# A change to a kernel

A Trainium2 kernel in Tile for eight cores. Each change is traced through the code before it is run; then its result is given, and at the end why.

## The inputs

From the reference program:

~~~python
D_MODEL = 1024
BATCH = 1
SEQ = 128
DEPTH = 2
DEC_BATCH = 1
DEC_SEQ = 512
PAST_LEN = 128
GRID_W = 64
CONV_W = 512
N_HEADS = 8
HEAD_DIM = 64
ATTN_W = N_HEADS * HEAD_DIM
POOL_W = 512
POOL_SIZES = (2, 4, 8, 16)
POOL_GROUP = POOL_W // len(POOL_SIZES)
N_BRANCH = 3
BRANCH_W = 512
WIN_H_MAX = 8
WIN_W = 16
Q_BLK_W = 16
K_BAND_W = Q_BLK_W + WIN_W
CTX_Q_BLOCK = 128
D_FF = 2816
CONV_K = 3
EPS = 1e-6
IN_W = 3 * CONV_W + 3 * ATTN_W + POOL_W + N_BRANCH * D_MODEL
kernel_name = "hybrid_diffusion_prefix_trunk_step"
F32 = jnp.float32
_drawn_inputs = setup_float32
def setup_float32(seed: int = 0) -> dict:
    key = jax.random.key(0)
    ks = jax.random.split(key, 24)
    nrm = jax.random.normal
    D = D_MODEL
    return {
        "x_prompt": nrm(ks[0], (BATCH, SEQ, D), F32),
        "x_sample": nrm(ks[1], (DEC_BATCH, DEC_SEQ, D), F32),
        "cache_kv": nrm(ks[2], (DEC_BATCH, DEPTH, 2, N_HEADS, PAST_LEN, HEAD_DIM), F32),
        "c": nrm(ks[3], (DEC_BATCH, D), F32),
        "c_ctx": nrm(ks[4], (D,), F32),
        "w_mod": nrm(ks[5], (DEPTH, D, 6 * D), F32) * (0.5 * D ** -0.5),
        "b_mod": nrm(ks[6], (DEPTH, 6 * D), F32) * 0.02,
        "g_norm1": 1.0 + 0.02 * nrm(ks[7], (DEPTH, D), F32),
        "g_norm2": 1.0 + 0.02 * nrm(ks[8], (DEPTH, D), F32),
        "w_in": nrm(ks[9], (DEPTH, D, IN_W), F32) * D ** -0.5,
        "conv_w": nrm(ks[10], (DEPTH, CONV_K, CONV_W), F32) * CONV_K ** -0.5,
        "rpb": nrm(ks[11], (DEPTH, N_HEADS, 2 * WIN_H_MAX - 1, 2 * WIN_W - 1), F32) * 0.1,
        "pool_w": nrm(ks[12], (DEPTH, len(POOL_SIZES), POOL_GROUP, POOL_GROUP), F32) * POOL_GROUP ** -0.5,
        "pool_scale": 1.0 + 0.02 * nrm(ks[13], (DEPTH, POOL_W), F32),
        "w_branch": nrm(ks[14], (DEPTH, N_BRANCH, BRANCH_W, D), F32) * BRANCH_W ** -0.5,
        "w_out": nrm(ks[15], (DEPTH, D, D), F32) * D ** -0.5,
        "ffn_w_up": nrm(ks[16], (DEPTH, D, 2 * D_FF), F32) * D ** -0.5,
        "ffn_conv": nrm(ks[17], (DEPTH, CONV_K, D_FF), F32) * CONV_K ** -0.5,
        "ffn_w_down": nrm(ks[18], (DEPTH, D_FF, D), F32) * D_FF ** -0.5,
        "g_final": 1.0 + 0.02 * nrm(ks[19], (D,), F32),
    }
def setup_float32(seed=0):
    import zlib
    import numpy as np
    out = dict(_drawn_inputs(seed))
    spreads = {}
    factors = {'cache_kv': 3.418,
     'g_norm1': 2.813,
     'g_norm2': 6.731,
     'rpb': 23.856,
     'pool_scale': 8.0,
     'g_final': 8.174}
    for name, (base, spread) in spreads.items():
        noise = np.random.default_rng([zlib.crc32(name.encode()), seed]).standard_normal(out[name].shape)
        drawn = base * np.exp(spread * noise) if base else spread * noise
        out[name] = __import__('jax').numpy.asarray(drawn.astype(out[name].dtype))
    for name, factor in factors.items():
        out[name] = (out[name] * factor).astype(out[name].dtype)
    return out
def setup_inputs():
    return {k: jnp.asarray(v).astype(jnp.bfloat16) for k, v in setup_float32(0).items()}
~~~

## The kernel

This version passes the check below. Parts that the changes do not touch are left out, as marked.

~~~python
import numpy as np
import ml_dtypes
import concourse.bass as bass
from concourse import mybir
ALL = ("core_a", "core_b", "hbm")
F32 = mybir.dt.float32
BF = mybir.dt.bfloat16
ACT = mybir.ActivationFunctionType
ALU = mybir.AluOpType
AX = mybir.AxisListType
G8 = [list(range(8))]
D = 1024
EPS = 1e-6
NEG = -1e30
def input_shard_spec():
    return {
        "cache_kv": (None, None, None, ALL, None, None),
        "c": (None, ALL),
        "c_ctx": (ALL,),
        "w_mod": (None, ALL, None),
        "g_norm2": (None, ALL),
        "g_final": (ALL,),
        "conv_w": (None, None, ALL),
        "rpb": (None, ALL, None, None),
        "w_branch": (None, None, None, ALL),
# ... lines 26 to 29 left out
def _pool_table():
    t = np.zeros((4, 128, 5, 144), np.float32)
    for g, w in enumerate((2, 4, 8, 16)):
        for N, tiles, base in ((512, 4, 0), (128, 1, 4)):
            for to in range(N):
                lo, hi = max(0, to - w // 2), min(N, to - w // 2 + w)
                for si in range(lo, hi):
                    i = si // 128
                    off = max(0, 128 * i - 8)
                    v = 1.0 / (hi - lo) - (1.0 if si == to else 0.0)
                    t[g, si - 128 * i, base + i, to - off] = v
    return t.astype(ml_dtypes.bfloat16)
def _mask_table():
    m = np.full((128, 3, 32), NEG, np.float32)
    for v, j in enumerate((0, 1, 3)):
        kb = min(max(j * 16 - 8, 0), 32)
        for q in range(128):
            qc = 16 * j + q % 16
            cs = min(max(qc - 8, 0), 48)
            for kk in range(32):
                if cs <= kb + kk < cs + 16:
                    m[q, v, kk] = 0.0
    return np.ascontiguousarray(m[::-1]).astype(ml_dtypes.bfloat16)
class Stream:
    pass
def kernel(tc, ins, outs):
    import contextlib
    nc = tc.nc
    V, A, T = nc.vector, nc.scalar, nc.tensor
    ET = mybir.EngineType
    pool_tab = nc.inline_tensor(_pool_table().reshape(4, 128, 720), name="pooltab")
    mask_tab = nc.inline_tensor(_mask_table().reshape(128, 96), name="masktab")
    ident_tab = nc.inline_tensor(np.eye(128, dtype=np.float32).astype(ml_dtypes.bfloat16), name="identtab")
    flip_tab = nc.inline_tensor(np.ascontiguousarray(np.eye(128, dtype=np.float32)[::-1]).astype(ml_dtypes.bfloat16), name="fliptab")
    rpb_pad = nc.dram_tensor("rpb_pad", [1024], BF)
    es = contextlib.ExitStack()
    with es:
        cp = es.enter_context(tc.sbuf_pool(name="const", bufs=1))
        wp = es.enter_context(tc.sbuf_pool(name="work", bufs=2))
        w1 = es.enter_context(tc.sbuf_pool(name="work1", bufs=1))
        xp = es.enter_context(tc.sbuf_pool(name="exch", bufs=1))
        pmm = es.enter_context(tc.psum_pool(name="pmm", bufs=5))
        pat = es.enter_context(tc.psum_pool(name="pat", bufs=3))
        es.enter_context(tc.manual_schedule(engines={ET.PE, ET.Activation, ET.DVE, ET.SP}))
        def psum_mm():
            return pmm.tile([128, 512], F32, name="mm")
        def psum_at():
            return pat.tile([128, 512], F32, name="at")
        def mm(out, lhsT, rhs, start, stop):
            return T.matmul(out, lhsT=lhsT, rhs=rhs, start=start, stop=stop, skip_group_check=True)
        AG = "R p f -> S p R f"
        sends = []
        def chain(i):
            if sends:
                tc.add_manual_dep(i, sends[-1].name, mybir.DependencyInfo(mybir.DependencyClass.NoSync, mybir.DependencyReason.DATA), reason="send order")
            sends.append(i)
        def exch(items, stream):
            with tc.collective(replica_groups=G8, shared_outs=[d for d, _, _ in items], sems=len(items), stream=stream) as cc:
                for k, (d, s, pat_) in enumerate(items):
                    sz = {"sizes": {"p": 16}} if "(p g)" in pat_ else {}
                    n = cc.remote_dma_broadcast_einops(d, s, remote_sem=cc.sems[k], repeat=pat_, **sz)
                    chain(nc.cur_bb.bb.instructions[-1])
                    cc.wait_inc(cc.sems[k], n, acquire=[d])
        flight = []
        def load(out, in_, depth=3, after=None):
            i = nc.sync.dma_start(out=out, in_=in_)
            dep = lambda o: tc.add_manual_dep(i.ins, o.ins.name, mybir.DependencyInfo(mybir.DependencyClass.Sync, mybir.DependencyReason.DATA), reason="pace")
            if len(flight) >= depth:
                dep(flight[-depth])
            if after is not None:
                dep(after)
            flight.append(i)
            return i
        cR = cp.tile([2, 128], BF, name="cR")
        A.dma_start(out=cR[0:1, :], in_=ins["c"][:, :])
        A.dma_start(out=cR[1:2, :], in_=ins["c_ctx"].rearrange("(o d) -> o d", o=1))
        ident = cp.tile([128, 128], BF, name="ident")
        A.dma_start(out=ident[:], in_=ident_tab[:, :])
        B2 = cp.tile([96, 128], BF, name="B2")
        A.dma_start(out=B2[:], in_=ins["b_mod"].rearrange("l (j d) -> (l j) d", d=128))
        R = cp.tile([64, 128], BF, name="R")
        V.memset(R[:], 0.0)
        A.dma_start(out=R[0:8, :], in_=ins["g_norm1"][0].rearrange("(k p) -> k p", p=128))
        wmod = [cp.tile([128, 48, 128], BF, name="wmod") for l in range(1)] * 2
        def load_wmod(l, q, **kw):
            return load(wmod[l][:, 8 * q:8 * q + 8, :].rearrange("p j d -> p (j d)"), ins["w_mod"][l][:, 1024 * q:1024 * q + 1024], **kw)
        for q in range(2):
            load_wmod(0, q, depth=4)
        S, P = Stream(), Stream()
        xn = xp.tile([128, 5, 1024], BF, name="xall", offset=0)
        for t in range(4):
            load(xn[:, t, :], ins["x_sample"][0, t * 128:(t + 1) * 128, :], depth=4)
        load(xn[:, 4, :], ins["x_prompt"][0], depth=4)
        pid = nc.sync.partition_id()
        flip = cp.tile([128, 128], BF, name="flip")
        rp1 = cp.tile([1, 1024], BF, name="rp1")
        V.memset(rp1[:], 0.0)
        nc.sync.dma_start(out=rp1[:, 32:32 + 930], in_=ins["rpb"].rearrange("l o r c -> o (l r c)"))
        def load_small():
            nc.sync.dma_start(out=R[9:11, :], in_=ins["g_norm2"][:, :])
            nc.sync.dma_start(out=R[11:12, :], in_=ins["g_final"].rearrange("(o d) -> o d", o=1))
            fc = ins["ffn_conv"].rearrange("l t d -> (l t) d")
            for m in range(3):
                w = 128 if m < 2 else 96
                nc.sync.dma_start(out=R[12 + 6 * m:18 + 6 * m, :w], in_=fc[:, m * 128:m * 128 + w])
            nc.sync.dma_start(out=R[30:38, :], in_=ins["pool_scale"].rearrange("l (g e) -> (l g) e", g=4))
            nc.sync.dma_start(out=R[38:44, :64], in_=ins["conv_w"].rearrange("l t d -> (l t) d"))
            nc.sync.dma_start(out=R[8:9, :], in_=ins["g_norm1"][1:2, bass.ds(pid * 128, 128)])
        G1F, G1O, G2O, GFO, FCV, PSC, CVW = 0, 8, 9, 11, 12, 30, 38
        for st, n, i, nm in ((S, 512, 0, "S"), (P, 128, 1, "P")):
            st.n, st.i, st.nm, st.nt = n, i, nm, n // 128
            st.h = cp.tile([128, 8, n], BF, name="h" + nm)
            st.u = [cp.tile([128, n + 2], BF, name="u%d" % m + nm) for m in range(3)]
            for t in st.u:
                nc.gpsimd.memset(t[:, 0:1], 0.0)
                nc.gpsimd.memset(t[:, n + 1:n + 2], 0.0)
            st.hm = cp.tile([64, n + 2], BF, name="hm" + nm)
            nc.gpsimd.memset(st.hm[:, 0:1], 0.0)
            nc.gpsimd.memset(st.hm[:, n + 1:n + 2], 0.0)
        wmf = wmod[0][:].rearrange("p j d -> p (j d)")
        xgs = [{k: wmf[:, o_:o_ + 8 * w_].rearrange("p (r f) -> p r f", r=8) for k, o_, w_ in (("A", 0, 256), ("B", 2048, 256), ("P", 4096, 128))},
               {k: cp.tile([128, 8, w_], BF, name="xg" + k)[:] for k, w_ in (("A", 258), ("B", 254), ("P", 128))}]
        ones = cp.tile([128, 128], BF, name="ones")
        V.memset(ones[:], 1.0)
        win, wbr, wout, wup, wdn, wp2, wb2, ckv, wbp, E, bmt = [], [], [], [], [], [], [], [], [], [], []
        for l in range(2):
            win.append(cp.tile([128, 8, 832], BF, name="win%d" % l))
            wbr.append(cp.tile([128, 2, 4, 128], BF, name="wbr%d" % l))
            wout.append(cp.tile([128, 8, 128], BF, name="wout%d" % l))
            wup.append(cp.tile([128, 8, 2, 352], BF, name="wup%d" % l))
            wdn.append(cp.tile([128, 8, 3, 128], BF, name="wdn%d" % l))
            wp2.append(wp2[0] if l else w1.tile([128, 4, 128], BF, name="wp2"))
            wb2.append(wb2[0] if l else w1.tile([128, 4, 128], BF, name="wb2"))
            ckv.append(cp.tile([128, 2, 64], BF, name="ckv%d" % l))
            wbp.append(cp.tile([128, 8, 128], BF, name="wbp%d" % l))
            E.append(cp.tile([128, 8, 48], BF, name="E%d" % l))
            bmt.append([cp.tile([128, 8, 32], BF, name="bm%d%d" % (l, v)) for v in range(3)])
        def load_win(l, secs, **kw):
            wi = ins["w_in"][l].rearrange("(k p) c -> p k c", p=128)
            for s in secs:
                if s < 7:
                    off = {0: 256, 3: 320, 1: 0, 4: 64, 2: 128, 5: 192, 6: 384}[s]
                    load(win[l][:, :, off:off + 64], wi[:, :, bass.ds(pid * 64 + s * 512, 64)], **kw)
                else:
                    b = s - 7
                    load(win[l][:, :, 448 + b * 128:576 + b * 128], wi[:, :, bass.ds(pid * 128 + 3584 + b * 1024, 128)], **kw)
                kw.pop("after", None)
        def load_ckv(l):
            load(ckv[l][:], ins["cache_kv"][0, l, :, 0, :, :].rearrange("v p d -> p v d"))
        def load_branch(l, **kw):
            wb = ins["w_branch"][l]
            load(wp2[l][:], ins["pool_w"][l].rearrange("g c e -> c g e"), **kw)
            load(wb2[l][:], wb[2].rearrange("(g e) c -> e g c", g=4))
            for b in range(2):
                load(wbr[l][:, b, :, :], wb[b].rearrange("(q g) c -> q g c", g=4))
        def load_out(l, **kw):
            load(wout[l][:], ins["w_out"][l].rearrange("(k p) c -> p k c", p=128), **kw)
        def load_up(l, **kw):
            wu = ins["ffn_w_up"][l].rearrange("(k p) (h c) -> p k h c", p=128, h=2)
            for kk in range(4):
                for h in range(2):
                    load(wup[l][:, 2 * kk:2 * kk + 2, h, :], wu[:, 2 * kk:2 * kk + 2, h, bass.ds(pid * 352, 352)], **kw)
                    kw.pop("after", None)
        def load_dn(l, **kw):
            wd = ins["ffn_w_down"][l].rearrange("(r q) c -> q r c", r=8)
            for m in range(3):
                w = 128 if m < 2 else 96
                load(wdn[l][:w, :, m, :], wd[m * 128:m * 128 + w, :, :], **kw)
                kw.pop("after", None)
        load_win(0, (1, 4, 2, 5, 0, 3), depth=4)
        nc.sync.dma_start(out=rpb_pad[:].rearrange("(o f) -> o f", o=1), in_=rp1[:])
        load_win(0, (6, 9), depth=4)
        mtab = cp.tile([128, 3, 32], BF, name="mtab")
        nc.sync.dma_start(out=mtab[:].rearrange("p a b -> p (a b)"), in_=mask_tab[:, :])
        def load_E(l):
            base = 32 + l * 465
            for r in range(8):
                src = bass.AP(rpb_pad, base + r * 31 - 16, [[1, 16], [31, 8], [1, 48]])
                nc.sync.dma_start(out=E[l][16 * r:16 * r + 16, :, :], in_=src)
        nc.sync.dma_start(out=flip[:], in_=flip_tab[:, :])
        load_E(0)
        btab = cp.tile([128, 5, 144], BF, name="btab")
        pidh = nc.sync.snap(pid // 2)
        load(btab[:].rearrange("p a b -> p (a b)"), pool_tab[bass.ds(pidh, 1), :, :].rearrange("o p f -> (o p) f"))
        load_ckv(0)
        load_win(0, (7,), depth=4)
        load_small()
        load_win(0, (8,), depth=4)
        for q in range(2, 6):
            load_wmod(0, q, depth=4)
        xo = win[1][:].rearrange("p k c -> p (k c)")[:, 0:640].rearrange("p (t d) -> p t d", t=5)
        load(xo[:, 0:4, :], ins["x_sample"][0, :, bass.ds(pid * 128, 128)].rearrange("(t p) d -> p t d", p=128))
        load(xo[:, 4, :], ins["x_prompt"][0, :, bass.ds(pid * 128, 128)])
        load_branch(0)
        load_out(0)
        pc = psum_at()
        pcb = pc[:].bitcast(BF)
        T.transpose(pcb[:, 0:2], cR[:, :], ident[0:2, 0:2])
        cf = cp.tile([128, 2], F32, name="cf")
        V.tensor_copy(cf[:], pcb[:, 0:2])
        cth = cp.tile([128, 2], F32, name="cth")
        A.activation(cth[:], cf[:], ACT.Tanh, scale=0.5)
        V.tensor_scalar(cth[:], cth[:], 1.0, 0.5, ALU.add, ALU.mult)
        cT = cp.tile([128, 2], BF, name="cT")
        V.tensor_tensor(cT[:], cth[:], cf[:], ALU.mult)
        C = cp.tile([128, 64], F32, name="C")
        bT = cp.tile([128, 96], F32, name="bT")
        msum, mod, av, gtv, shb, mg8 = [], [], [], [], [], []
        for l in range(2):
            msum.append(cp.tile([128, 6, 8, 2], F32, name="msum%d" % l))
            mod.append(cp.tile([128, 6, 2], F32, name="mod%d" % l))
            av.append(cp.tile([128, 2, 2], F32, name="av%d" % l))
            gtv.append(cp.tile([128, 2], F32, name="gtv%d" % l))
            shb.append(cp.tile([128, 2, 8, 2], BF, name="shb%d" % l))
            mg8.append(mg8[0] if l else [cp.tile([128, 8, 32], F32, name="mg8a"), cp.tile([128, 8, 64], F32, name="mg8b")])
        pidv = nc.vector.partition_id()
        def mods_send(l, q):
            ps = psum_at()
            lo, hi = (0, 16) if q == 0 else (16, 48)
            for jk in range(lo, hi):
                mm(ps[:, 2 * (jk - lo):2 * (jk - lo) + 2], wmod[l][:, jk, :], cT[:], True, True)
            w = 2 * (hi - lo)
            mp = w1.tile([128, w], F32, name="mp%d" % q)
            V.tensor_copy(mp[:], ps[:, 0:w])
            exch([(mg8[l][q][:], mp[:], AG)], "M")
        def mods_recv(l, q):
            lo, hi = (0, 16) if q == 0 else (16, 48)
            ms = msum[l][:].rearrange("p j k s -> p (j k s)")[:, 2 * lo:2 * hi]
            V.tensor_reduce(ms, mg8[l][q][:].rearrange("p r c -> p c r"), axis=AX.X, op=ALU.add)
            mj = msum[l][:].rearrange("p j k s -> p (j k) s")[:, lo:hi, :]
            V.tensor_tensor(mj, mj, bT[:, 48 * l + lo:48 * l + hi].unsqueeze(2).broadcast_to([128, hi - lo, 2]), ALU.add)
        def mods_own(l):
            V.tensor_copy(mod[l][:].unsqueeze(2), msum[l][:, :, bass.ds(pidv, 1), :])
            for i in range(2):
                g = C[:, G1O:G1O + 1] if i == 0 else C[:, G2O + l:G2O + l + 1]
                if (l, i) != (0, 0):
                    V.tensor_scalar(av[l][:, i, :], mod[l][:, 1 + 3 * i, :], 1.0, g, ALU.add, ALU.mult)
                    V.tensor_copy(shb[l][:, i, :, :], msum[l][:, 3 * i, :, :])
            V.tensor_scalar(gtv[l][:], mod[l][:, 2, :], 0.5, None, ALU.mult)
        bias = [[cp.tile([128, 6, 2], F32, name="bias%d%d" % (l, i)) for i in range(2)] for l in range(2)]
        hb = [cp.tile([128, 3, 2], F32, name="hb%d" % l) for l in range(2)]
        nc.gpsimd.memset(bias[0][0][:], 0.0)
        nc.gpsimd.memset(hb[0][:], 0.0)
        def make_bias(l, i):
            ps = psum_at()
# ... lines 275 to 288 left out
            else:
                pv = ps[:, 0:12].rearrange("p (h t s) -> p h t s", h=2, t=3)
                bv = b[:].rearrange("p (h t) s -> p h t s", h=2)
                V.tensor_copy(bv[:, :, 0:2, :], pv[:, :, 0:2, :])
                V.tensor_copy(bv[:96, :, 2, :], pv[:96, :, 2, :])
        def make_pool_w(l, between):
            pt_ = psum_at()
            ptb_ = pt_[:].bitcast(BF)
            for g in range(4):
                T.transpose(ptb_[:, g * 128:(g + 1) * 128], wp2[l][:, g, :], ident[:])
            pwT = w1.tile([128, 8, 2, 64], BF, name="pwT")
            for g in range(4):
                V.tensor_scalar(pwT[:, 2 * g:2 * g + 2, :, :],
                                ptb_[:, g * 128:(g + 1) * 128].rearrange("p (r c) -> p r c", r=2).unsqueeze(2).broadcast_to([128, 2, 2, 64]),
                                C[:, PSC + 4 * l + g:PSC + 1 + 4 * l + g], None, ALU.mult)
            between()
            for hf in range(2):
                ps = psum_at()
                for rr in range(4):
                    r = hf * 4 + rr
                    mm(ps[:, rr * 128:(rr + 1) * 128], pwT[:, r, :, :].rearrange("p a c -> p (a c)"), wb2[l][:, r // 2, :], True, True)
                A.copy(wbp[l][:, hf * 4:hf * 4 + 4, :].rearrange("p r c -> p (r c)"), ps[:])
        def make_biasmask(l):
            for v, o in enumerate((16, 8, 0)):
                nc.gpsimd.tensor_tensor(bmt[l][v][:], E[l][:, :, o:o + 32], mtab[:, v, :].unsqueeze(1).broadcast_to([128, 8, 32]), ALU.add)
        I32 = mybir.dt.int32
        def newton_rsqrt(src, nb, scale):
            m = wp.tile([128, 5], F32, name="nm")[:, :nb]
            y = wp.tile([128, 5], F32, name="ny")[:, :nb]
            h = wp.tile([128, 5], F32, name="nh")[:, :nb]
            t = wp.tile([128, 5], F32, name="nt")[:, :nb]
            V.tensor_scalar(m, src, scale, EPS, ALU.mult, ALU.add)
            V.tensor_scalar(y.bitcast(I32), m.bitcast(I32), -0.5, float(0x5F3759DF), ALU.mult, ALU.add)
            V.tensor_scalar(h, m, -0.5, None, ALU.mult)
# ... lines 323 to 327 left out
        sqb = {k: cp.tile([128, w_], BF, name="sq" + k) for k, w_ in (("A", 384), ("B", 256), ("P", 128))}
        sss = [{k: cp.tile([128, 8, 3], F32, name="ss%s%d" % (k, q)) for k in "ABP"} for q in range(2)]
        for k in "AB":
            nc.gpsimd.memset(sqb[k][:], 0.0)
        NB = {"A": 3, "B": 2, "P": 1}
        def norm_x(st, key, lo, hi, a):
            n = hi - lo
            x = st.x[:, lo:hi]
            A.activation(sqb[key][:, :n], x, ACT.Square)
            xa = w1.tile([128, 258], BF, name="xa" + key)
            V.tensor_scalar(xa[:, :n], x, a, None, ALU.mult)
            return xa
        def norm_send(q_, key, n, xa):
            nb = (n + 127) // 128
            ps = psum_at()
            for q in range(nb):
                mm(ps[:, q:q + 1], sqb[key][:, 128 * q:128 * q + 128], ones[:, 0:1], True, True)
            row = w1.tile([128, 3], F32, name="row" + key)
            V.tensor_copy(row[:, :nb], ps[:, 0:nb])
            exch([(sss[q_][key][:, :, 0:nb], row[:, 0:nb], AG), (xgs[q_][key][:, :, :n], xa[:, :n], AG)], key)
        def norm_stats(q_, key, n):
            nb = (n + 127) // 128
            tot = wp.tile([128, 3], F32, name="ntot")
            V.tensor_reduce(tot[:, :nb], sss[q_][key][:, :, 0:nb].rearrange("p r q -> p q r"), axis=AX.X, op=ALU.add)
            y = newton_rsqrt(tot[:, :nb], nb, 1.0 / D)
            dgs = w1.tile([128, NB[key], 128], BF, name="dgs" + key)
            for q in range(nb):
                w = min(128, n - 128 * q)
                V.tensor_scalar(dgs[:, q, :w], ident[:, :w], y[:, q:q + 1], None, ALU.mult)
            return dgs
        def norm_apply(q_, st, key, lo, hi, dgs):
            n = hi - lo
            pr_ = psum_at()
            for q in range((n + 127) // 128):
                w = min(128, n - 128 * q)
                mm(pr_[:, 128 * q:128 * q + w], ones[:], dgs[:, q, :w], True, True)
            rst = w1.tile([128, 258], BF, name="rst" + key)
            A.copy(rst[:, :n], pr_[:, :n])
            for k0, k1 in ((0, 2), (2, 8)):
                V.tensor_tensor(st.h[:, k0:k1, lo:hi], xgs[q_][key][:, k0:k1, :n], rst[:, :n].unsqueeze(1).broadcast_to([128, k1 - k0, n]), ALU.mult)
        def gemm(ps, lhs, rhs, ks=8):
            for k in range(ks):
                r = mm(ps, lhs(k), rhs(k), k == 0, k == ks - 1)
            return r
        def sm_head(ps, ncols):
            nmx = wp.tile([128, 1], F32, name="nmx")
            V.tensor_reduce(nmx[:], ps[:, :ncols], axis=AX.X, op=ALU.max, negate=True)
            pr = wp.tile([128, 384], BF, name="pr")
            sm = wp.tile([128, 1], F32, name="smx")
            A.activation(pr[:, :ncols], ps[:, :ncols], ACT.Exp, bias=nmx[:], accum_out=sm[:])
            return pr, sm
        def sm_norm(sm):
            rc = wp.tile([128, 1], F32, name="rc")
            V.reciprocal(rc[:], sm[:])
            dg = wp.tile([128, 128], BF, name="dg")
            V.tensor_scalar(dg[:], ident[:], rc[:], None, ALU.mult)
            return dg
        def sm_tr(pr, dg, ncols):
            pp = psum_at()
            for t in range(ncols // 128):
                mm(pp[:, t * 128:(t + 1) * 128], pr[:, t * 128:(t + 1) * 128], dg[:], True, True)
            pT = wp.tile([128, 384], BF, name="pT")
            A.copy(pT[:, :ncols], pp[:, :ncols])
            return pT
        def win_sec(st, l, ps, s, lo, hi, p0=0):
            return gemm(ps[:, p0 + lo:p0 + hi], lambda k: win[l][:, k, s * 128:s * 128 + 128], lambda k: st.h[:, k, lo:hi])
        def region(st, nm, shape, off):
            return xp.tile(shape, BF, name=nm, offset=off)
        def conv_y(st, l, pbq, q0):
            n, i, nm = st.n, st.i, st.nm
            b = bias[l][0]
            cw = lambda t: C[0:64, CVW + 3 * l + t:CVW + 1 + 3 * l + t]
            cy = w1.tile([64, n], BF, name="cy" + nm)
            cv = w1.tile([64, n], BF, name="cv" + nm)
            return [lambda: V.tensor_scalar(cy[:], st.hm[:, 0:n], cw(0), None, ALU.mult),
                    lambda: V.scalar_tensor_tensor(cy[:], st.hm[:, 1:n + 1], cw(1), cy[:], ALU.mult, ALU.add),
                    lambda: V.scalar_tensor_tensor(cy[:], st.hm[:, 2:n + 2], cw(2), cy[:], ALU.mult, ALU.add),
                    lambda: V.scalar_tensor_tensor(cv[:], pbq[0:64, q0:q0 + n], b[0:64, 2, i:i + 1], cy[:], ALU.add, ALU.mult)], cv
        def pool_pz(st, l, ps, c0):
            for t in range(st.nt):
                for k in range(8):
                    mm(ps[:, c0 + t * 64:c0 + (t + 1) * 64], st.h[:, k, t * 128:(t + 1) * 128], win[l][:, k, 384:448], k == 0, k == 7)
        def pool_band(st, pzs):
            n = st.n
            pd = psum_mm()
            tb = 0 if st.i == 0 else 4
            for t in range(st.nt):
                lo, hi = max(0, 128 * t - 8), min(n, 128 * t + 136)
                mm(pd[0:64, lo:hi], pzs[:, t, :], btab[:, tb + t, 0:hi - lo], t == 0, t == st.nt - 1)
            pl = w1.tile([128, n // 2], BF, name="pl" + st.nm)
            for hf in range(2):
                A.copy(pl[64 * hf:64 * hf + 64, :], pd[0:64, hf * (n // 2):(hf + 1) * (n // 2)])
            return pl
        def pool_proj(st, l, plg, outs_):
            for r in range(8):
                for hf in range(2):
                    mm(outs_[hf], wbp[l][64 * hf:64 * hf + 64, r, :], plg[64 * hf:64 * hf + 64, r, :], r == 0, r == 7)
        HALF = "R (p g) f -> S (R p) g f"
        def gates(st, l, b_):
            n, i, nm = st.n, st.i, st.nm
            pg = psum_mm()
            g = w1.tile([128, n], BF, name="g%d" % b_ + nm)
            st.g[b_] = g
            def piece(ks, lo=0, hi=n):
                for k in ks:
                    mm(pg[:, lo:hi], win[l][:, k, 448 + b_ * 128:576 + b_ * 128], st.h[:, k, lo:hi], k == 0, k == 7)
            def fin():
                A.activation(g[:], pg[:, :n], ACT.Tanh, bias=hb[l][:, b_, i:i + 1], scale=0.5)
            return piece, fin
        def mixer(l, norm_b, norm_p, hooks):
            run = lambda k: hooks.get(k, lambda: None)()
            b = bias[l][0]
            S.g, P.g = [None] * 3, [None] * 3
            pck, pbq, phv = psum_mm(), psum_mm(), psum_mm()
            cb = 256
            win_sec(S, l, pck, 0, 0, cb)
            if l == 0:
                norm_b[0]()
            win_sec(S, l, pbq, 2, 0, cb)
            win_sec(S, l, phv, 1, 0, cb)
            if l == 0:
                norm_b[1]()
            else:
                norm_b()
            ga, fa = gates(S, l, 2)
            if l == 1:
                ga(range(8), 0, cb)
                run("sec")
            r = win_sec(S, l, pck, 0, cb, 512)
            ck = w1.tile([128, 512], BF, name="ckS")
            A.activation(ck[:], pck[:], ACT.Identity, bias=b[:, 0, 0:1])
            if l == 0:
                norm_p()
            win_sec(S, l, pbq, 2, cb, 512)
            qT = w1.tile([128, 512], BF, name="qTS")
            V.tensor_scalar(qT[64:128, :].rearrange("p (j r q) -> p r j q", j=4, r=8),
                            pbq[64:128, :].rearrange("p (r j q) -> p r j q", r=8, j=4), b[64:128, 2, 0:1], 0.125, ALU.add, ALU.mult)
            ptv = psum_at()
            pvb = ptv[:].bitcast(BF)
            T.transpose(pvb[0:64, 512:640], ckv[l][:, 0, :], ident[:])
            ktc = w1.tile([128, 128], BF, name="ktc")
            V.tensor_copy(ktc[64:128, :], pvb[0:64, 512:640])
            win_sec(S, l, phv, 1, cb, 512)
            vb = w1.tile([128, 4, 8, 32], BF, name="vb")
            pa_ = phv[64:128, :]
            for j0 in range(2):
                o_ = vb[64:128, j0::2, :, :]
                i_ = bass.AP(pa_.tensor, pa_.offset + 8 * j0, [list(pa_.ap[0]), [24, 2], [64, 8], [1, 32]])
                A.activation(o_, i_, ACT.Identity, bias=b[64:128, 1, 0:1])
            def score(j):
                kb = min(max(16 * j - 8, 0), 32)
                v = (0, 1, 1, 2)[j]
                sc = psum_at()
                mm(sc[:, 0:256], flip[:], bmt[l][v][:].rearrange("p a b -> p (a b)"), True, False)
                ql = qT[64:128, 128 * j:128 * j + 128]
                kr = ck[64:128, :].rearrange("p (r c) -> p r c", c=64)[:, :, kb:kb + 32]
                mm(sc[:, 0:256], ql, kr, False, False)
                mm(sc[:, 256:384], ql, ktc[64:128, :], False, True)
                return sc
            po = [None, None]
            vn = w1.tile([128, 8, 64], BF, name="vnS")
            def pv(j, pT):
                for t in range(3):
                    vt = vn[:, 2 * j + t, :] if t < 2 else ckv[l][:, 1, :]
                    pv.last = mm(po[j // 2][64:128, (j % 2) * 128:(j % 2) * 128 + 128], vt, pT[:, t * 128:(t + 1) * 128], t == 0, t == 2)
            at = w1.tile([64, 512], BF, name="atS")
            def at_out(q):
                V.tensor_copy(at[:, q * 256:(q + 1) * 256].rearrange("p (r j q) -> p r j q", r=8, j=2),
                              po[q][64:128, 0:256].rearrange("p (j r q) -> p r j q", j=2, r=8))
                exch([(S.atg[q][:], at[:, q * 256:(q + 1) * 256], HALF)], "AB"[q])
            plg = region(S, "plgS", [128, 8, 256], 0)
            S.atg = [region(S, "atg%dS" % q, [128, 4, 256], 4096 + 2048 * q) for q in range(2)]
            cvg = region(S, "cvgS", [128, 4, 512], 8192)
            h0 = sm_head(score(0), 384)
            h1 = sm_head(score(1), 384)
            V.scalar_tensor_tensor(S.hm[:, 1:513], phv[0:64, :], b[0:64, 1, 0:1], ck[0:64, :], ALU.add, ALU.mult)
# ... lines 504 to 506 left out
            pzs = w1.tile([128, 4, 64], BF, name="pzsS")
# ... lines 508 to 517 left out
            pl = pool_band(S, pzs)
            exch([(plg[:], pl[:], AG)], "C")
            d1 = sm_norm(h1[1])
            if l == 0:
                ga(range(0, 4))
            else:
                ga(range(0, 8), cb, 512)
                norm_p()
            po[0] = psum_mm()
            pv(0, T0)
            T1 = sm_tr(h1[0], d1, 384)
            cops, cv = conv_y(S, l, pbq, 0)
            cops[0]()
            h3 = sm_head(score(3), 384)
            d2 = sm_norm(h2[1])
            if l == 0:
                ga(range(4, 8))
            pv(1, T1)
            at_out(0)
            fa()
            T2 = sm_tr(h2[0], d2, 384)
            cops[1]()
            gb, fb = gates(S, l, 0)
            gb(range(0, 4))
            run("mod0")
            d3 = sm_norm(h3[1])
            po[1] = psum_mm()
            pv(2, T2)
            T3 = sm_tr(h3[0], d3, 384)
            cops[2]()
            gb(range(4, 8))
            fb()
            pv(3, T3)
            cops[3]()
            exch([(cvg[:], cv[:], HALF)], "C")
            at_out(1)
            load_up(l, depth=2, after=pv.last)
            load_dn(l, depth=2)
            gc, fc_ = gates(S, l, 1)
            make_pool_w(l, lambda: gc(range(0, 8)))
            fc_()
            run("own")
            p2 = [psum_mm(), psum_mm()]
            pool_proj(S, l, plg, [p[:, :256] for p in p2])
            t2 = w1.tile([128, 512], BF, name="gt2S")
            for hf in range(2):
                V.scalar_tensor_tensor(t2[:, 256 * hf:256 * hf + 256], S.g[2][:, 256 * hf:256 * hf + 256], 1.0, p2[hf][:, :256], ALU.add, ALU.mult)
            p0 = psum_mm()
            for a in range(4):
                mm(p0[:], wbr[l][:, 0, a, :], cvg[:, a, :], a == 0, a == 3)
            t0 = w1.tile([128, 512], BF, name="gt0S")
            V.scalar_tensor_tensor(t0[:], S.g[0][:], 1.0, p0[:], ALU.add, ALU.mult)
            m1 = w1.tile([128, 512], BF, name="m1S")
            V.tensor_tensor(m1[:], t2[:], t0[:], ALU.add)
            p1 = psum_mm()
            for q in range(2):
                for a in range(4):
                    mm(p1[:].rearrange("p (r c) -> p r c", r=8)[:, :, 32 * q:32 * q + 32], wbr[l][:, 1, a, :],
                       S.atg[q][:, a, :].rearrange("p (r c) -> p r c", r=8), a == 0, a == 3)
            t1 = w1.tile([128, 512], BF, name="gt1S")
            m2 = w1.tile([128, 512], BF, name="m2S")
            mgs = []
            for q, s_ in enumerate((slice(0, 258), slice(258, 512))):
                w_ = s_.stop - s_.start
                V.scalar_tensor_tensor(t1[:, s_], S.g[1][:, s_], 1.0, p1[:, s_], ALU.add, ALU.mult)
                V.tensor_tensor(m2[:, s_], m1[:, s_], t1[:, s_], ALU.add)
                mg = region(S, "mg%dS" % q, [128, 8, w_], 12288 + 4128 * q)
                exch([(mg[:], m2[:, s_], AG)], "AB"[q])
                mgs.append(mg)
            pp_ = psum_mm()
            for s in range(3):
                win_sec(P, l, pp_, s, 0, 128, 128 * s)
            pool_pz(P, l, pp_, 384)
            ckP = w1.tile([128, 128], BF, name="ckP")
            A.activation(ckP[:], pp_[:, 0:128], ACT.Identity, bias=b[:, 0, 1:2])
            pzsP = w1.tile([128, 1, 64], BF, name="pzsP")
            A.copy(pzsP[:].rearrange("p t c -> p (t c)"), pp_[:, 384:448])
            qTP = w1.tile([128, 128], BF, name="qTP")
            V.tensor_scalar(qTP[64:128, :], pp_[64:128, 256:384], b[64:128, 2, 1:2], 0.125, ALU.add, ALU.mult)
            vT = w1.tile([128, 128], BF, name="vTP")
# ... lines 598 to 607 left out
            kv = w1.tile([128, 2, 64], BF, name="kvP")
# ... lines 609 to 612 left out
            x1 = w1.tile([128, 512], F32, name="x1S")
# ... lines 614 to 625 left out
            TP = sm_tr(hP[0], dP, 128)
# ... lines 627 to 634 left out
            atP = w1.tile([64, 128], BF, name="atP")
# ... lines 636 to 641 left out
            atgP = region(P, "atgP", [128, 4, 128], 24640)
            exch([(plgP[:], plP[:], AG), (atgP[:], atP[:], HALF), (cgP[:], cvP[:], HALF)], "P")
            def p_branch():
                p_branch_(l, plgP, atgP, cgP)
            return p_branch
        def p_branch_(l, plgP, atgP, cgP):
# ... lines 648 to 653 left out
            for b_ in (2, 1, 0):
                t = w1.tile([128, 128], BF, name="gt%dP" % b_)
                if b_ < 2:
                    V.scalar_tensor_tensor(t[:], P.g[b_][:], 1.0, pq[:, b_ * 128:(b_ + 1) * 128], ALU.add, ALU.mult)
                else:
                    V.scalar_tensor_tensor(t[:, 0:64], P.g[b_][:, 0:64], 1.0, pq[:, 256:320], ALU.add, ALU.mult)
                    V.scalar_tensor_tensor(t[:, 64:128], P.g[b_][:, 64:128], 1.0, pq2[:, 320:384], ALU.add, ALU.mult)
                ts.append(t)
            m1P = w1.tile([128, 128], BF, name="m1P")
            V.tensor_tensor(m1P[:], ts[0][:], ts[1][:], ALU.add)
            m2P = w1.tile([128, 128], BF, name="m2P")
            V.tensor_tensor(m2P[:], m1P[:], ts[2][:], ALU.add)
            mgP = region(P, "mgP", [128, 8, 128], 20544)
            exch([(mgP[:], m2P[:], AG)], "P")
            P.mg = mgP
        def p_out(l):
            mgP = P.mg
            pmP = psum_at()
            gemm(pmP[:, 0:128], lambda k: wout[l][:, k, :], lambda k: mgP[:, k, :])
            x1P = w1.tile([128, 128], F32, name="x1P")
            V.scalar_tensor_tensor(x1P[:], pmP[:, 0:128], gtv[l][:, 1:2], P.x[:], ALU.mult, ALU.add)
            P.x = x1P
            xaP = norm_x(P, "P", 0, 128, av[l][:, 1, 1:2])
            norm_send(1, "P", 128, xaP)
        CH = {"A": (S, 0, 258, 0, 256), "B": (S, 258, 512, 256, 512), "P": (P, 0, 128, 0, 128)}
        first = {}
        def ffn_up(l, key, hooks={}):
# ... lines 681 to 683 left out
            for m in range(3):
# ... lines 685 to 688 left out
                A.activation(u[:w, 1 + ulo:1 + uhi], pu[:w, :uhi - ulo], ACT.Identity, bias=b[:w, m, i:i + 1])
                pv = psum_mm()
                gemm(pv[:w, :n], lambda k: wup[l][:, k, 1, m * 128:m * 128 + w], lambda k: st.h[:, k, lo:hi])
                cw = lambda t: C[0:w, FCV + 6 * m + 3 * l + t:FCV + 1 + 6 * m + 3 * l + t]
                t0 = wp.tile([128, 258], BF, name="t0")
# ... lines 694 to 696 left out
                ge = wp.tile([128, 258], BF, name="ge")
                A.activation(ge[:w, :n], t0[:w, :n], ACT.Gelu_apprx_tanh)
                ac = wp.tile([128, 256], BF, name="ac")
                V.scalar_tensor_tensor(ac[:w, :n], pv[:w, :n], b[:w, 3 + m, i:i + 1], ge[:w, :n], ALU.add, ALU.mult)
                exch([(actg[0:w, m, :, :], ac[:w, :n], AG)], key + str(m))
                if m == 0:
                    first[key] = r
# ... lines 704 to 706 left out
        def ffn_down(l, key, actg, hook=None):
# ... lines 708 to 716 left out
            if key != "B":
                st.x2 = w1.tile([128, st.n], F32, name="x2" + st.nm)
            V.scalar_tensor_tensor(st.x2[:, lo:hi], pd[:, :n], mod[l][:, 5, i:i + 1], st.x[:, lo:hi], ALU.mult, ALU.add)
            return q
        tiny = cp.tile([1, 1], F32, name="tiny")
        V.memset(tiny[:], 0.0)
        def warm(func):
            A.activation(tiny[:], tiny[:], func)
        fin_pending = []
        def final_send(st, t, key):
            sl = slice(t * 128, (t + 1) * 128)
            xf = wp.tile([128, 128], BF, name="xf")
            V.tensor_scalar(xf[:], st.x2[:, sl], C[:, GFO:GFO + 1], None, ALU.mult)
            sq = wp.tile([128, 128], BF, name="sqf")
            A.activation(sq[:], st.x2[:, sl], ACT.Square)
            px = psum_at()
            mm(px[:, 256:257], sq[:], ones[:, 0:1], True, True)
            T.transpose(px[:].bitcast(BF)[:, 0:128], xf[:], ident[:])
            xt = wp.tile([128, 128], BF, name="xt")
            V.tensor_copy(xt[:], px[:].bitcast(BF)[:, 0:128])
            sf = wp.tile([128, 1], F32, name="sf")
            V.tensor_copy(sf[:], px[:, 256:257])
            slot = t if st.i == 0 else 4
            g = win[0][:].rearrange("p k c -> p (k c)")[:, 1024 * slot:1024 * slot + 1024].rearrange("p (r c) -> p r c", r=8)
            sg = cp.tile([128, 8, 1], F32, name="sg%d" % slot)
            exch([(sg[:], sf[:], AG), (g, xt[:], AG)], key)
            fin_pending.append((st, t, g, sg))
        def final_recv():
            st, t, g, sg = fin_pending.pop(0)
            tot = wp.tile([128, 1], F32, name="tot")
            V.tensor_reduce(tot[:], sg[:].rearrange("p r o -> p (r o)"), axis=AX.X, op=ALU.add)
            tot = newton_rsqrt(tot[:], 1, 1.0 / D)
            slot = t if st.i == 0 else 4
            y = wmod[0][:, 8 * slot:8 * slot + 8, :]
            V.tensor_scalar(y, g, tot, None, ALU.mult)
            o = outs[1] if st.i == 0 else outs[0]
            nc.sync.dma_start(out=o[0, t * 128:(t + 1) * 128, :], in_=y.rearrange("p r d -> p (r d)"))
        mods_send(0, 0)
        pt = psum_at()
        ptb = pt[:].bitcast(BF)
        T.transpose(ptb[:, 0:96], B2[:, :], ident[0:96, 0:96])
        T.transpose(ptb[:, 128:136], R[0:8, :], ident[0:8, 0:8])
        V.tensor_copy(bT[:], ptb[:, 0:96])
        V.tensor_copy(C[:, 0:8], ptb[:, 128:136])
        ssq = cp.tile([128, 5], F32, name="ssq")
        junk = xp.tile([128, 1024], BF, name="junk", offset=10240)
        junk2 = xp.tile([128, 1024], BF, name="junk2", offset=12288)
        def sq_v(t):
            V.scalar_tensor_tensor(junk2[:], xn[:, t, :], 1.0, xn[:, t, :], ALU.mult, ALU.mult, accum_out=ssq[:, t:t + 1])
        def sq_a(t):
            A.activation(junk[:], xn[:, t, :], ACT.Square, accum_out=ssq[:, t:t + 1])
        dg0 = win[1][:].rearrange("p k c -> p (k c)")[:, 640:1280].rearrange("p (t d) -> p t d", t=5)
        sh = lambda k, i: msum[0][:, 0, k, i:i + 1]
        a0 = cp.tile([128, 8, 2], F32, name="a0")
        def rows(lo, hi):
            rs = newton_rsqrt(ssq[:, lo:hi], hi - lo, 1.0 / D)
            for t in range(lo, hi):
                V.tensor_scalar(dg0[:, t, :], ident[:], rs[:, t - lo:t - lo + 1], None, ALU.mult)
        def half_t(q, kp):
            px = psum_at() if kp % 2 else psum_mm()
            for kk in range(2):
                for t in range(2):
                    k = 2 * kp + kk
                    mm(px[:, kk * 256 + t * 128:kk * 256 + (t + 1) * 128], xn[:, 2 * q + t, k * 128:(k + 1) * 128], dg0[:, 2 * q + t, :], True, True)
            return px
        def half_e(q, kp, px, eng):
            for kk in range(2):
                k = 2 * kp + kk
                o_, i_ = S.h[:, k, 256 * q:256 * q + 256], px[:, kk * 256:kk * 256 + 256]
                if eng == "A":
                    A.activation(o_, i_, ACT.Identity, bias=sh(k, 0), scale=a0[:, k, 0:1])
                else:
                    V.tensor_scalar(o_, i_, a0[:, k, 0:1], sh(k, 0), ALU.mult, ALU.add)
# ... lines 790 to 802 left out
        def start_b0():
            pB.extend(half_t(1, kp) for kp in range(2))
            half_e(1, 0, pB[0], "V")
            half_e(1, 1, pB[1], "A")
        def start_b1():
            pB.extend(half_t(1, kp) for kp in range(2, 4))
            half_e(1, 2, pB[2], "V")
            half_e(1, 3, pB[3], "A")
            rows(4, 5)
        def start_p():
            for hf in range(2):
                px = psum_at()
                for kk in range(4):
                    k = 4 * hf + kk
                    mm(px[:, kk * 128:(kk + 1) * 128], xn[:, 4, k * 128:(k + 1) * 128], dg0[:, 4, :], True, True)
                for kk in range(4):
                    k = 4 * hf + kk
                    if hf:
                        A.activation(P.h[:, k, :], px[:, kk * 128:(kk + 1) * 128], ACT.Identity, bias=sh(k, 1), scale=a0[:, k, 1:2])
                    else:
                        V.tensor_scalar(P.h[:, k, :], px[:, kk * 128:(kk + 1) * 128], a0[:, k, 1:2], sh(k, 1), ALU.mult, ALU.add)
        def late_consts():
            pt2 = psum_at()
            ptb2 = pt2[:].bitcast(BF)
            T.transpose(ptb2[:, 0:64], R[:, :], ident[0:64, 0:64])
            V.tensor_copy(C[:], ptb2[:, 0:64])
        make_biasmask(0)
        kvgs = [cp.tile([128, 8, 128], BF, name="kvg%d" % l) for l in range(2)]
        def own_x():
            for st, t0_ in ((S, 0), (P, 4)):
                px = psum_at()
                pxb = px[:].bitcast(BF)
                for t in range(st.nt):
                    T.transpose(pxb[:, t * 128:(t + 1) * 128], xo[:, t0_ + t, :], ident[:])
                st.x = w1.tile([128, st.n], F32, name="x2" + st.nm)
                V.tensor_copy(st.x[:], pxb[:, :st.n])
        def npp0():
            start_p()
            late_consts()
        def own0():
            own_x()
        hold = {}
        for l in range(2):
            if l == 0:
                p_branch = mixer(0, (start_b0, start_b1), npp0, {"own": own0, "mod0": lambda: mods_send(0, 1), "mods": lambda: (mods_recv(0, 1), mods_own(0))})
            else:
                def nb():
                    norm_apply(0, S, "B", 256, 512, norm_stats(0, "B", 256))
                def npp():
                    norm_apply(0, P, "P", 0, 128, norm_stats(0, "P", 128))
                p_branch = mixer(1, nb, npp, {})
            hold["B"] = norm_stats(1, "B", 254)
            def hkA0():
                norm_apply(1, S, "B", 258, 512, hold["B"])
                if l == 0:
                    for q in range(6):
                        load_wmod(1, q, depth=2, after=first["A"] if q == 0 else None)
                    load_win(1, (1, 4, 2, 5, 0, 3, 6, 9, 7, 8), depth=2)
                    load_E(1)
                    load_ckv(1)
            def hkA2():
                p_branch()
                exch([(kvgs[l][:], P.kv[:].rearrange("p v d -> p (v d)"), AG)], "M")
            ga_ = ffn_up(l, "A", {0: hkA0, 2: hkA2})
            def hkB0():
                if l == 0:
                    mods_send(1, 0)
                    mods_send(1, 1)
                    make_biasmask(1)
            def hkB2():
                if l == 0:
                    mods_recv(1, 0)
                    mods_recv(1, 1)
                    mods_own(1)
            gb_ = ffn_up(l, "B", {0: hkB0, 1: lambda: p_out(l), 2: hkB2})
            for v in range(2):
                nc.sync.dma_start(out=outs[2][0, l, v].rearrange("h p d -> p h d"),
                                  in_=kvgs[l][:].rearrange("p h (v d) -> p h v d", v=2)[:, :, v, :])
            ffn_down(l, "A", ga_)
            if l == 0:
                xs = S.x
                S.x = S.x2
                xaA = norm_x(S, "A", 0, 256, av[1][:, 0, 0:1])
                S.x = xs
                norm_apply(1, P, "P", 0, 128, norm_stats(1, "P", 128))
                gp_ = ffn_up(l, "P", {0: lambda: norm_send(0, "A", 256, xaA)})
                warm(ACT.Exp)
                hold["A"] = norm_stats(0, "A", 256)
                q = ffn_down(0, "B", gb_)
                load_branch(1, depth=2, after=q)
                load_out(1, depth=2)
                S.x = S.x2
                xaB = norm_x(S, "B", 256, 512, av[1][:, 0, 0:1])
# ... lines 896 to 912 left out
~~~

## The check

Each version is built for the chip and then run in the instruction-level simulator with its race detector on. The run must end, and the outputs must be finite and agree with the reference within bounds. A version can fail by a data race, a semaphore race, a deadlock, NaN or inf, wrong values, a read of memory that it has not written, or a refusal by the build. The simulator fills memory that was never written with NaN and refuses most reads of bytes that still belong to an earlier tile. Tile gives a tile its slot at its first write; tiles of one tag take their slots in the order in which the code first writes them, while other ready work may be reordered; a deadlock over slots is found when the kernel is built.

## Change 1, to the kernel above

~~~diff
--- before.py
+++ after.py
@@ -83,13 +83,19 @@
             if sends:
                 tc.add_manual_dep(i, sends[-1].name, mybir.DependencyInfo(mybir.DependencyClass.NoSync, mybir.DependencyReason.DATA), reason="send order")
             sends.append(i)
-        def exch(items, stream):
+        groups = []
+        def exch(items, stream, lag=2):
+            n0 = len(nc.cur_bb.bb.instructions)
             with tc.collective(replica_groups=G8, shared_outs=[d for d, _, _ in items], sems=len(items), stream=stream) as cc:
+                if len(groups) >= lag:
+                    for i in nc.cur_bb.bb.instructions[n0:]:
+                        tc.add_manual_dep(i, groups[-lag].name, mybir.DependencyInfo(mybir.DependencyClass.NoSync, mybir.DependencyReason.DATA), reason="ready order")
                 for k, (d, s, pat_) in enumerate(items):
                     sz = {"sizes": {"p": 16}} if "(p g)" in pat_ else {}
                     n = cc.remote_dma_broadcast_einops(d, s, remote_sem=cc.sems[k], repeat=pat_, **sz)
                     chain(nc.cur_bb.bb.instructions[-1])
                     cc.wait_inc(cc.sems[k], n, acquire=[d])
+            groups.append(sends[-1])
         flight = []
         def load(out, in_, depth=3, after=None):
             i = nc.sync.dma_start(out=out, in_=in_)
@@ -126,15 +132,17 @@
         V.memset(rp1[:], 0.0)
         nc.sync.dma_start(out=rp1[:, 32:32 + 930], in_=ins["rpb"].rearrange("l o r c -> o (l r c)"))
         def load_small():
-            nc.sync.dma_start(out=R[9:11, :], in_=ins["g_norm2"][:, :])
-            nc.sync.dma_start(out=R[11:12, :], in_=ins["g_final"].rearrange("(o d) -> o d", o=1))
+            def small(out, in_):
+                chain(nc.gpsimd.dma_start(out=out, in_=in_).ins)
+            small(R[9:11, :], ins["g_norm2"][:, :])
+            small(out=R[11:12, :], in_=ins["g_final"].rearrange("(o d) -> o d", o=1))
             fc = ins["ffn_conv"].rearrange("l t d -> (l t) d")
             for m in range(3):
                 w = 128 if m < 2 else 96
-                nc.sync.dma_start(out=R[12 + 6 * m:18 + 6 * m, :w], in_=fc[:, m * 128:m * 128 + w])
-            nc.sync.dma_start(out=R[30:38, :], in_=ins["pool_scale"].rearrange("l (g e) -> (l g) e", g=4))
-            nc.sync.dma_start(out=R[38:44, :64], in_=ins["conv_w"].rearrange("l t d -> (l t) d"))
-            nc.sync.dma_start(out=R[8:9, :], in_=ins["g_norm1"][1:2, bass.ds(pid * 128, 128)])
+                small(out=R[12 + 6 * m:18 + 6 * m, :w], in_=fc[:, m * 128:m * 128 + w])
+            small(out=R[30:38, :], in_=ins["pool_scale"].rearrange("l (g e) -> (l g) e", g=4))
+            small(out=R[38:44, :64], in_=ins["conv_w"].rearrange("l t d -> (l t) d"))
+            load_E(0, small)
         G1F, G1O, G2O, GFO, FCV, PSC, CVW = 0, 8, 9, 11, 12, 30, 38
         for st, n, i, nm in ((S, 512, 0, "S"), (P, 128, 1, "P")):
             st.n, st.i, st.nm, st.nt = n, i, nm, n // 128
@@ -201,19 +209,18 @@
         load_win(0, (6, 9), depth=4)
         mtab = cp.tile([128, 3, 32], BF, name="mtab")
         nc.sync.dma_start(out=mtab[:].rearrange("p a b -> p (a b)"), in_=mask_tab[:, :])
-        def load_E(l):
+        def load_E(l, dma):
             base = 32 + l * 465
             for r in range(8):
                 src = bass.AP(rpb_pad, base + r * 31 - 16, [[1, 16], [31, 8], [1, 48]])
-                nc.sync.dma_start(out=E[l][16 * r:16 * r + 16, :, :], in_=src)
+                dma(out=E[l][16 * r:16 * r + 16, :, :], in_=src)
         nc.sync.dma_start(out=flip[:], in_=flip_tab[:, :])
-        load_E(0)
+        nc.sync.dma_start(out=R[8:9, :], in_=ins["g_norm1"][1:2, bass.ds(pid * 128, 128)])
         btab = cp.tile([128, 5, 144], BF, name="btab")
         pidh = nc.sync.snap(pid // 2)
         load(btab[:].rearrange("p a b -> p (a b)"), pool_tab[bass.ds(pidh, 1), :, :].rearrange("o p f -> (o p) f"))
         load_ckv(0)
         load_win(0, (7,), depth=4)
-        load_small()
         load_win(0, (8,), depth=4)
         for q in range(2, 6):
             load_wmod(0, q, depth=4)
@@ -222,6 +229,9 @@
         load(xo[:, 4, :], ins["x_prompt"][0, :, bass.ds(pid * 128, 128)])
         load_branch(0)
         load_out(0)
+        load_dn(0)
+        load_up(0, depth=2)
+        load_E(1, nc.sync.dma_start)
         pc = psum_at()
         pcb = pc[:].bitcast(BF)
         T.transpose(pcb[:, 0:2], cR[:, :], ident[0:2, 0:2])
@@ -468,6 +478,9 @@
             ktc = w1.tile([128, 128], BF, name="ktc")
             V.tensor_copy(ktc[64:128, :], pvb[0:64, 512:640])
             win_sec(S, l, phv, 1, cb, 512)
+            if l == 1:
+                load_dn(1, depth=2, after=r)
+                load_up(1, depth=2)
             vb = w1.tile([128, 4, 8, 32], BF, name="vb")
             pa_ = phv[64:128, :]
             for j0 in range(2):
@@ -551,8 +564,6 @@
             cops[3]()
             exch([(cvg[:], cv[:], HALF)], "C")
             at_out(1)
-            load_up(l, depth=2, after=pv.last)
-            load_dn(l, depth=2)
             gc, fc_ = gates(S, l, 1)
             make_pool_w(l, lambda: gc(range(0, 8)))
             fc_()
@@ -752,6 +763,7 @@
             o = outs[1] if st.i == 0 else outs[0]
             nc.sync.dma_start(out=o[0, t * 128:(t + 1) * 128, :], in_=y.rearrange("p r d -> p (r d)"))
         mods_send(0, 0)
+        load_small()
         pt = psum_at()
         ptb = pt[:].bitcast(BF)
         T.transpose(ptb[:, 0:96], B2[:, :], ident[0:96, 0:96])
@@ -858,7 +870,6 @@
                     for q in range(6):
                         load_wmod(1, q, depth=2, after=first["A"] if q == 0 else None)
                     load_win(1, (1, 4, 2, 5, 0, 3, 6, 9, 7, 8), depth=2)
-                    load_E(1)
                     load_ckv(1)
             def hkA2():
                 p_branch()
~~~

### Trace

1. Hunks in the diff's order.
 - `exch`: gains `groups` and `lag=2`. Instructions present on entry to `tc.collective` get a NoSync dependency on the last send of the group two back.
 - `load_small`: its writes to `R` rows 9 to 43 move from `nc.sync` to `nc.gpsimd`, chained into `sends`. Its `R[8:9]` load is taken out, and `load_E(0, small)` is appended.
 - `load_E`: takes a `dma` callable. `R[8:9]` is loaded on SP after `flip`. The old calls to `load_E(0)` and `load_small()` go.
 - After `load_out(0)`: `load_dn(0)`, `load_up(0, depth=2)` and `load_E(1, nc.sync.dma_start)` are added.
 - `mixer`: for `l == 1`, `load_dn(1, after=r)` and `load_up(1)` follow the third `win_sec`. The old pair after `at_out(1)` goes.
 - After `mods_send(0, 0)`: `load_small()`.
 - `hkA0`: `load_E(1)` is removed.

2. The ready ordering, by hand.
 - Group 0 is `mods_send(0, 0)`: `groups` is empty, so no edge is added, and its send is appended.
 - The next group in mixer 0 finds length 1, less than 2, so again no edge.
 - The third group has length 2, and its entry instructions wait behind `groups[-2]`, the send of group 0.
 - A middle group k waits behind send k-2, and the last does the same.
 - Question: can the ready signal of k be needed before send k-2 can issue? Send k-2 needs its source, the peers' readiness for k-2, and earlier sends through `chain`. Sources come from instructions traced earlier, which depend only on receives of earlier groups.
 - Peers' readiness for k-2 hangs on their send k-4, a lower index. All eight cores trace the same list, so every edge points to an earlier trace position and the index strictly falls. No cycle forms, locally or across cores.

3. Does the loop name the right instructions?
 - `n0 = len(nc.cur_bb.bb.instructions)` is taken before the `with`, and the slice is read right after entry, before any remote DMA of this group. It therefore covers only what entry emitted.
 - If entry emits nothing there, the loop is empty and harmless. `groups[-lag].name` is the name of an instruction object of the same kind that `chain` stores.
 - `groups.append(sends[-1])` runs after the items, so it stores this group's own last send, not a later small DMA.
 - The edge only delays a ready signal. It takes no wait off a destination, so a peer's write cannot land earlier than before.

4. `chain(nc.gpsimd.dma_start(...).ins)`.
 - `load` already uses `i.ins` on the result of a `dma_start`, so the attribute exists there. The first `small` hangs behind the send of `mods_send(0, 0)`, because `load_small()` follows that call.
 - The DMAs number 1 + 1 + 3 + 1 + 1 = 7 on `R`, then 8 on `E[0]`. The next send hangs behind the eighth.
 - NoSync carries order without a completion wait. Question: does any chained pair need a completion wait that only the chain would supply? The `R` rows are 9-10, 11, 12-17, 18-23, 24-29, 30-37 and 38-43, all disjoint. `E[0]` rows are `16 * r` to `16 * r + 16`, disjoint too. No pair shares destination bytes.

5. Legality of the moved DMAs.
 - Sources and destinations are all bf16, so no cast arises, and none is a transpose. The Trainium skill's DMA page gives plain copies to either issuing path.
 - The only `pid` use in `load_small` was the `R[8:9]` load, and that stays on `nc.sync`, whose register `pid` is. The gpsimd DMAs have static addresses.
 - The `E` source starts at 32 - 16 = 16 for `l = 0, r = 0`. Its largest element for `l = 1, r = 7` is 497 + 217 - 16 + 15 + 217 + 47 = 977, below 1024.
 - Each `E` DMA has 16 × 8 = 128 runs of 96 bytes, a modest descriptor count.

6. `rpb_pad` across queues.
 - Writer: `nc.sync.dma_start(out=rpb_pad[:]...)`, traced between two `load_win(0, ...)` calls. Readers: eight gpsimd DMAs through `bass.AP(rpb_pad, ...)`, traced later, and `load_E(1)` on SP, also later.
 - The same DMA page says that sharing a queue orders nothing between a write and a later read. The former SP readers therefore also rested on a tracked dependency over this tensor; queue position gave them nothing that moving to gpsimd takes away.
 - Writer and readers name the same tensor and overlap, so the semaphore is Tile's to place in both cases.
 - The wait sits on Pool. The SP write depends only on `rp1`, and the SP work ahead of it never waits for Pool. No cycle arises.

7. Readers of `R` and `E[0]`.
 - `late_consts` transposes all of `R` inside `npp0`, traced after `load_small()`, so it finds writers for rows 0 to 43. Rows 44 to 63 hold the `V.memset`.
 - The `R[0:8, :]` transpose follows `load_small()` in trace order, but its rows come from the ACT DMA. Even a dependency on the whole tile would wait only for Pool DMAs behind send 0, whose matmuls PE has already issued.
 - `make_biasmask(0)` reads `E[0]`, `mtab` and is traced after `load_small()`. `load_E` is defined before that call runs.

8. Early `load_dn(0)`, `load_up(0)`, `load_E(1)`.
 - `wdn0`, `wup0` and `E1` are `cp` tiles with one name per layer, so their slots are shared with nothing. Aliases in printed code lie in `win[1]` (`xo`, `dg0`), `wmod` (`xgs`, final `y`) and `win[0]` (final `g`), and none lies in these three tiles.
 - No earlier reader exists for the new writes to overtake. `pv.last` was only pacing.
 - `ffn_up` and `ffn_down` are partly left out, but they are called after these loads, as before.
 - The `w < 128` case for `m = 2` writes the same 96 rows as before.

9. Layer 1 loads.
 - `r` is `gemm`'s last matmul, the same kind of value that `first[key]` hands to `after`. It is set before the new `if l == 1`.
 - SP follows program order and waits for that matmul, which needs `win[1]`, loaded by SP much earlier, and `S.h` from received data. None of that lies behind the wait on SP.
 - Each layer's up and down weights are still loaded exactly once: `l = 0` up front, `l = 1` here. `wdn1` and `wup1` have no earlier readers.
 - `make_biasmask(1)` in `hkB0` reads `E[1]`, written far earlier.

10. Weighing. No new tile or PSUM bank is taken, so space is unchanged. The riskiest new access is the gpsimd read of `rpb_pad` written from SP. It closes on the overlapping accesses to the one tensor `rpb_pad`, for which Tile places the wait. The riskiest new ordering is ready k behind send k-2, closed by `groups[-lag]` always pointing to an earlier position of a list that is the same on all cores. Two limits remain: what `tc.collective` emits on entry is not printed, and the Trainium skill does not say how its ready signals are built. The forecast is a pass.

Verdict before the run: it passes the check (chance of passing: 82 in 100).

### Result

The version passed the check.

## Why change 1 passed

A near version produced NaN or inf:

~~~text
concourse.bass_interp.WorkerFailure: Worker process crashed during simulation: 1 (exit code 1), 2 (exit code 1), 3 (exit code 1), 4 (exit code 1), 5 (exit code 1), 6 (exit code 1), 7 (exit code 1), 8 (exit code 1)
Worker 1 raised bass_rust.NonfiniteError: rpb_pad has 6144 nan elements, 100%
(The other workers' errors are in this exception's `raised`, and on stderr.)
~~~

From that version to this one:

~~~diff
--- before.py
+++ after.py
@@ -135,5 +135,4 @@
             def small(out, in_):
                 chain(nc.gpsimd.dma_start(out=out, in_=in_).ins)
-            small(rpb_pad[:].rearrange("(o f) -> o f", o=1), rp1[:])
             small(R[9:11, :], ins["g_norm2"][:, :])
             small(out=R[11:12, :], in_=ins["g_final"].rearrange("(o d) -> o d", o=1))
@@ -207,4 +206,5 @@
                 kw.pop("after", None)
         load_win(0, (1, 4, 2, 5, 0, 3), depth=4)
+        nc.sync.dma_start(out=rpb_pad[:].rearrange("(o f) -> o f", o=1), in_=rp1[:])
         load_win(0, (6, 9), depth=4)
         mtab = cp.tile([128, 3, 32], BF, name="mtab")
~~~

The most fragile point is the order in which the code traces the write of `rpb_pad` and its readers. This change adds `load_E(1, nc.sync.dma_start)` just after `load_up(0, depth=2)`, while `load_small()` is called only later, after `mods_send(0, 0)`.

In the near version the write stood inside `load_small`, as `small(rpb_pad[:]...)`. `load_E(0, small)` in the same function still followed it, but the SP reads of `load_E(1)` were traced ahead of it. An access traced before the writer gets no wait for that write; the later write waits for the read instead. Those reads found DRAM that nothing had written.

The message fits: 16 × 8 × 48 = 6144 elements is exactly one `load_E` DMA over `[[1, 16], [31, 8], [1, 48]]`, and all of them are NaN. It names the buffer, not the instruction, so `load_E(1)` is likely, by trace order.

The passing line is `nc.sync.dma_start(out=rpb_pad[:]...)` between two `load_win(0, ...)` calls, ahead of both readers. Tile's tracking then makes each reader wait for it. That wait matters, since the Trainium skill's DMA page gives a shared queue no write-before-read order. The rule comes from the code and Tile's dependency tracking; the message confirms it.

On a chip. No chip run of this version is shown, and a pass in the simulator leaves that open.

The trace in hindsight. The forecast was right. Step 6 decided it: it places the writer between two `load_win(0, ...)` calls and finds both readers, `load_E(1)` among them, "also later". Recounted, its companion figures in step 5 hold: the start is 16 and the top element is 977.

Step 1 is false in one phrase, "follow the third `win_sec`": the new loads follow the sixth `win_sec` call of `mixer`. Nothing rests on it. Step 7 is too narrow in "would wait only for Pool DMAs": a dependency on the whole tile `R` would also cover the SP load of `R[8:9]`, traced earlier still. That load waits for no PE work, so the conclusion stands.

Steps 2 and 3 relied on what `tc.collective` emits on entry, which is not printed, and step 8 passed over the left-out parts of `ffn_up` and `ffn_down`. The pass settles for the simulator that the ready edges form no cycle and that the moved DMAs build.

To carry over. When a load is hoisted or a group of DMAs is moved into a helper called later, check for each DRAM scratch buffer that its write is still traced before every read, including reads on other queues and for the other layer.
